# A change to a kernel

A Trainium2 kernel in Tile. Each change is traced through the code before it is run; then its result is given, and at the end why.

## The inputs

From the reference program:

~~~python
D_MODEL = 1024
BATCH = 1
SEQ = 256
DEPTH = 2
MIX_WIDTH = D_MODEL
POOL_WIDTH = MIX_WIDTH // 2
POOL_WINDOWS = (2, 4, 8, 16)
POOL_GROUPS = len(POOL_WINDOWS)
POOL_GC = POOL_WIDTH // POOL_GROUPS
N_HEADS = 4
QK_NOPE = 128
QK_ROPE = 64
V_HEAD = 128
QK_HEAD = QK_NOPE + QK_ROPE
MLA_WIDTH = N_HEADS * V_HEAD
Q_LORA = 384
KV_LORA = 256
ROPE_THETA = 10000.0
SOFTMAX_SCALE = 1.0 / math.sqrt(QK_HEAD)
Q_BLOCK = 128
IN_COLS = POOL_WIDTH + Q_LORA + KV_LORA + QK_ROPE
D_FF = 2816
N_SUBLAYERS = 3
EPS = 1e-6
DEPTH_2 = 1
D_MIX = D_MODEL
D_SSM = D_MIX // 2
D_ATTN = D_MIX - D_SSM
SSM_GROUP = 16
N_SSM_GROUPS = D_SSM // SSM_GROUP
SSM_STATE = 64
DT_MIN = 1e-3
DT_MAX = 1e-1
HEAD_DIM = 64
N_HEADS_2 = D_ATTN // HEAD_DIM
MOBA_BLOCK = 256
MOBA_TOPK = 3
Q_CHUNK = 16
D_FF_2 = -(-8 * D_MODEL // (3 * 256)) * 256
RMS_EPS = 1e-6
_first_inputs = second_inputs
_narrow_inputs = second_inputs
_drawn_inputs = setup_inputs
def setup_inputs(seed=0):
    out = dict(first_inputs(seed))
    for name, value in second_inputs(seed + 1).items():
        if name != "x":
            out[name + "_2"] = value
    return out
def setup_inputs(seed=0):
    import zlib
    import numpy as np
    out = dict(_drawn_inputs(seed))
    spreads = {}
    factors = {'q_a_norm': 3.371, 'ssm_a_re_2': 2.887}
    for name, (base, spread) in spreads.items():
        noise = np.random.default_rng([zlib.crc32(name.encode()), seed]).standard_normal(out[name].shape)
        drawn = base * np.exp(spread * noise) if base else spread * noise
        out[name] = __import__('jax').numpy.asarray(drawn.astype(out[name].dtype))
    for name, factor in factors.items():
        out[name] = (out[name] * factor).astype(out[name].dtype)
    return out
~~~

## The kernel

This version passes the check below. Parts that the changes do not touch are left out, as marked.

~~~python
import math
from contextlib import ExitStack
import numpy as np
import concourse.bass as bass
import concourse.tile as tile
from concourse import mybir
from concourse._compat import with_exitstack
F32 = mybir.dt.float32
F32R = mybir.dt.float32r
I32 = mybir.dt.int32
AF = mybir.ActivationFunctionType
ALU = mybir.AluOpType
AX = mybir.AxisListType
PSUM = bass.MemoryType.PSUM
P = 128
D = 1024
S = 256
F = 2816
NF = F // P
ND = D // P
EPS = 1e-6
NEG = -1.0e30
WCH = 2048
ROWS = {}
_n = 0
for _name, _r in (
    ("c", 8), ("ffn1_norm", 16), ("mix_norm", 16), ("ffn2_norm", 16), ("pool_scale", 8),
    ("q_a_norm", 6), ("kv_a_norm", 4), ("final_norm", 8), ("g_pre_mix_2", 8), ("b_glu_2", 4),
    ("g_ssm_out_2", 4), ("g_attn_out_2", 4), ("g_post_mix_2", 8), ("g_pre_ffn_2", 8),
    ("ssm_d_2", 4), ("ssm_a_re_2", 16), ("ssm_a_im_2", 16), ("ssm_log_dt_2", 16), ("ada_b", 144),
# ... lines 31 to 33 left out
NROWS = -(-_n // P) * P
ADA_PARTS = [(0, 1), (0, 0), (0, 2), (0, 4), (0, 3), (0, 5), (0, 7), (0, 6), (0, 8), (1, 1), (1, 0), (1, 2),
             (1, 4), (1, 3), (1, 5), (1, 7), (1, 6), (1, 8)]
C_ID, C_PERM, C_MASK, C_SEL, C_INV, C_SGN, C_CNT = 0, 128, 256, 640, 644, 645, 646
NCONST = C_CNT + 4 * 16
@with_exitstack
def kernel_body(ctx: ExitStack, tc: tile.TileContext, a: dict, out: bass.AP):
    nc = tc.nc
    dve, act, pool, pe, sp = nc.vector, nc.scalar, nc.gpsimd, nc.tensor, nc.sync
    keep = ctx.enter_context(tc.tile_pool(name="keep", bufs=1))
    wraw = ctx.enter_context(tc.tile_pool(name="wraw", bufs=4))
    whi = ctx.enter_context(tc.tile_pool(name="whi", bufs=3))
    wlo = ctx.enter_context(tc.tile_pool(name="wlo", bufs=2))
    tmp = ctx.enter_context(tc.tile_pool(name="tmp", bufs=2))
    sml = ctx.enter_context(tc.tile_pool(name="sml", bufs=2))
    pm = ctx.enter_context(tc.tile_pool(name="pm", bufs=2, space=PSUM))
    ps = ctx.enter_context(tc.tile_pool(name="ps", bufs=4, space=PSUM))
    early = ExitStack()
    wada = early.enter_context(tc.tile_pool(name="wada", bufs=1))
    def kt(shape, name, dt=F32):
        return keep.tile(shape, dt, name=name, tag=name)
    def big():
        return pm.tile([P, 2, 512], F32, name="pmt", tag="pmt")
    def bank():
        return ps.tile([P, 512], F32, name="pst", tag="pst")
    def mm(o, l, r, st, sp_):
        pe.matmul(o, l, r, start=st, stop=sp_)
    def mm3(o, wh, wl, xh, xl, st, sp_):
        mm(o, wh, xh, st, False)
        mm(o, wh, xl, False, False)
        mm(o, wl, xh, False, sp_)
    cst = kt([P, NCONST], "cst")
    sp.dma_start(cst, a["cst"])
    setup = ExitStack()
    first = setup.enter_context(tc.tile_pool(name="first", bufs=1))
    rows = first.tile([P, NROWS // P, P], F32, name="rows", tag="rows")
    sp.dma_start(rows, a["rows"].rearrange("(b p) c -> p b c", p=P))
    posi = first.tile([P, S], I32, name="posi", tag="posi", bufs=1)
# ... lines 72 to 79 left out
    for b in range(NROWS // P):
        t = bank()
        pe.transpose(t[:, :P], rows[:, b, :], ident)
        act.copy(cols[:, b * P:(b + 1) * P], t[:, :P])
    def col(name, i=0, n=None):
        r0, r = ROWS[name]
        n = r if n is None else n
        return cols[:, r0 + i:r0 + i + n]
    c_act = kt([P, 8], "c_act")
    act.activation(c_act, col("c"), AF.Silu)
    mods = [kt([P, 9, 8], f"mod{l}") for l in range(2)]
    stream = []
    def add_w(src, key):
        stream.append((key, src))
    def add_ada(i):
        for k in range(8):
            stream.append(("ada", i, k))
    ada_state = {}
    def ada_step(e):
        _, g, k = e
        raw = wraw.tile([P, WCH], F32, name="raw", tag="raw")
        sp.dma_start(raw, a["ada_w"][g, k])
        if k == 0:
            ada_state["acc"] = wada.tile([P, WCH], F32, name="adacc", tag="adacc", bufs=1)
# ... lines 104 to 108 left out
        if k < 7:
            return
        pt = bank()
        for s in range(4):
            mm(pt[32 * s:32 * s + 32, :], ones[:, :32], acc[:, s * 512:(s + 1) * 512], True, True)
        row = wada.tile([P, 512], F32, name="adrow", tag="adrow", bufs=1)
        act.copy(row, pt)
        pc = bank()
        for i in range(4):
            mm(pc[:, 4 * i:4 * i + 4], row[:, i * P:(i + 1) * P], sel4, True, True)
        for gi in range(2):
            l, p = ADA_PARTS[2 * g + gi]
# ... lines 121 to 125 left out
                in1=bb.rearrange("p (h i) -> p h i", h=2), op=ALU.add)
    ready = {}
    state = {"i": 0}
    cur = {}
    def pump_one():
        e = stream[state["i"]]
        state["i"] += 1
        if e[0] == "ada":
            ada_step(e)
            return
        key, src = e
        n = 1
        for d_ in src.shape[1:]:
            n *= d_
        raw = wraw.tile([P, WCH], F32, name="raw", tag="raw")
        sp.dma_start(raw[:, :n], src)
        h = whi.tile([P, WCH], F32R, name="whi", tag="whi")
        act.copy(h[:, :n], raw[:, :n])
        lo = wlo.tile([P, WCH], F32R, name="wlo", tag="wlo")
        dve.tensor_tensor(out=lo[:, :n], in0=raw[:, :n], in1=h[:, :n].bitcast(F32), op=ALU.subtract)
        ready[key] = (h, lo)
    AHEAD = 2
    def pump_to(key):
        idx = next(j for j in range(len(stream)) if stream[j][0] == key)
        seen = 0
        tgt = idx + 1
        while tgt < len(stream) and seen < AHEAD:
            if stream[tgt][0] != "ada":
                seen += 1
            tgt += 1
        while state["i"] < tgt:
            pump_one()
    def weight(key, **dims):
        pump_to(key)
        h, lo = ready.pop(key)
        return h, lo
    def mix(wl, al):
        na, nw = len(al), len(wl)
        j = 0
        for i, w in enumerate(wl):
            while j < na and (j * nw) <= i * na:
                stream.append(al[j])
                j += 1
            stream.append(w)
        stream.extend(al[j:])
    def collect(fn, *args):
        k = len(stream)
        fn(*args)
        r = stream[k:]
        del stream[k:]
        return r
    def ffn_gu(tag, w):
        return [((tag, "gu", f), w[f].rearrange("p g k c -> p (g k c)")) for f in range(NF)]
    def ffn_dn(tag, w):
        return [((tag, "dn", d, h), w[d, :, 11 * h:11 * h + 11].rearrange("p f c -> p (f c)"))
                for d in range(ND) for h in range(2)]
    def mix1(l):
        r = [(("m", l, "z", i), a["w_in"][l, i].rearrange("p m k c -> p (m k c)")) for i in range(3)]
        r.append((("m", l, "kv"), a["w_kv_b"][l]))
        r += [(("m", l, "z", i), a["w_in"][l, i].rearrange("p m k c -> p (m k c)")) for i in (3, 4)]
        r += [(("m", l, "q", i), a["w_q_b"][l, i].rearrange("p m k c -> p (m k c)")) for i in range(2)]
        r += [(("m", l, "o", g, i), a["w_out"][l, g, i].rearrange("p m k c -> p (m k c)"))
              for g in range(2) for i in range(2)]
        return r
# ... lines 190 to 216 left out
    mh = kt([P, ND, 258], "mh", F32R)
    ml = kt([P, ND, 258], "ml", F32R)
    pool.memset(mh[:, :, 256:258].bitcast(F32), 0.0)
    pool.memset(ml[:, :, 256:258].bitcast(F32), 0.0)
    def split(hi, lo, src, scale=None):
        if scale is None:
            act.copy(hi, src)
            dve.tensor_tensor(out=lo, in0=src, in1=hi.bitcast(F32), op=ALU.subtract)
        else:
            act.activation(hi, src, AF.Copy, scale=scale)
            dve.scalar_tensor_tensor(out=lo, in0=src, scalar=scale, in1=hi.bitcast(F32),
                                     op0=ALU.mult, op1=ALU.subtract)
    def scaled_gain(name, i, l, part):
        g = sml.tile([P, 8], F32, name="gsc", tag="gsc", bufs=3)
        dve.scalar_tensor_tensor(out=g, in0=mods[l][:, part, :], scalar=1.0, in1=col(name, i, 8),
                                 op0=ALU.add, op1=ALU.mult)
        return g
    def gate_col(l, part, f):
        g = sml.tile([P, 8], F32, name="gate", tag="gate", bufs=3)
        dve.tensor_scalar(out=g, in0=mods[l][:, part, :], scalar1=f, scalar2=None, op0=ALU.mult)
        return g
    def shift_in(l, part):
        act.copy(mh[:, :, 256:257], mods[l][:, part, :].unsqueeze(2))
        dve.tensor_tensor(out=ml[:, :, 256:257], in0=mods[l][:, part, :].unsqueeze(2),
                          in1=mh[:, :, 256:257].bitcast(F32), op=ALU.subtract)
    class SumSq:
        def __init__(self, tag="ssq"):
            self.t = tmp.tile([P, S], F32, name=tag, tag=tag, bufs=2 if tag == "ssq" else 1)
            self.first = True
        def add(self, src, scale=1.0, bias=0.0):
            if self.first:
                act.activation(self.t, src, AF.Square, scale=scale, bias=bias)
                self.first = False
            else:
                q = tmp.tile([P, S], F32, name="sq", tag="sq", bufs=2)
                act.activation(q, src, AF.Square, scale=scale, bias=bias)
                pool.tensor_tensor(out=self.t, in0=self.t, in1=q, op=ALU.add)
        def mean(self, n):
            pt = bank()
            for b in range(2):
                mm(pt[:, b:b + 1], self.t[:, b * P:(b + 1) * P], ones[:, 0:1], True, True)
            v = sml.tile([P, 2], F32, name="msq", tag="msq", bufs=4)
            dve.tensor_scalar(out=v, in0=pt[:, 0:2], scalar1=1.0 / n, scalar2=None, op0=ALU.mult)
            return v
    def rsqrt(v, n=2):
        e = sml.tile([P, n], F32, name="rs_e", tag="rs_e", bufs=4)
        dve.tensor_scalar(out=e, in0=v, scalar1=EPS, scalar2=None, op0=ALU.add)
        u = sml.tile([P, n], F32, name="rs_u", tag="rs_u", bufs=4)
        y = sml.tile([P, n], F32, name="rs_y", tag="rs_y", bufs=6)
        dve.tensor_scalar(out=u.bitcast(I32), in0=e.bitcast(I32), scalar1=1, scalar2=None,
                          op0=ALU.logical_shift_right)
        dve.tensor_scalar(out=y.bitcast(I32), in0=u.bitcast(I32), scalar1=-1.0, scalar2=float(0x5F3759DF),
                          op0=ALU.mult, op1=ALU.add)
        for _ in range(3):
            dve.tensor_tensor(out=u, in0=y, in1=y, op=ALU.mult)
            dve.scalar_tensor_tensor(out=u, in0=u, scalar=-0.5, in1=e, op0=ALU.mult, op1=ALU.mult)
            dve.scalar_tensor_tensor(out=y, in0=u, scalar=1.5, in1=y, op0=ALU.add, op1=ALU.mult)
        return y
    def spread(y):
        dg = tmp.tile([P, S], F32, name="diag", tag="diag", bufs=2)
        for b in range(2):
            dve.tensor_scalar(out=dg[:, b * P:(b + 1) * P], in0=ident, scalar1=y[:, b:b + 1],
                              scalar2=None, op0=ALU.mult)
        pt = bank()
        mm(pt[:, :S], ones, dg, True, True)
        r = tmp.tile([P, S], F32, name="rrep", tag="rrep", bufs=4)
        act.copy(r, pt[:, :S])
        return r
    def over_tokens(r):
        return r.unsqueeze(1).to_broadcast([P, 2, S])
    def ffn_up(tag, r, shifted, gh, gl):
        N = 258 if shifted else 256
        for f in range(NF):
            wh, wl = weight((tag, "gu", f))
            wh = wh.rearrange("p (g k c) -> p g k c", g=2, k=8)
            wl = wl.rearrange("p (g k c) -> p g k c", g=2, k=8)
            pt = big()
            for g in range(2):
                for k in range(8):
                    mm3(pt[:, g, :N], wh[:, g, k], wl[:, g, k], mh[:, k, :N], ml[:, k, :N], k == 0, k == 7)
            t = cur["p"].tile([P, 2, S], F32, name="t_gu", tag="t_gu", bufs=2)
            dve.tensor_tensor(out=t, in0=pt[:, :, :S], in1=over_tokens(r), op=ALU.mult)
            sg = tmp.tile([P, S], F32, name="t_s", tag="t_s", bufs=2)
            gg = cur["p"].tile([P, S], F32, name="t_g", tag="t_g", bufs=2)
            if shifted:
                bc = sml.tile([P, 2], F32, name="bc", tag="bc", bufs=3)
                dve.tensor_copy(bc.unsqueeze(2), pt[:, :, 256:257])
                act.activation(sg, t[:, 0], AF.Silu, bias=bc[:, 0:1])
                dve.scalar_tensor_tensor(out=gg, in0=t[:, 1], scalar=bc[:, 1:2], in1=sg,
                                         op0=ALU.add, op1=ALU.mult)
            else:
                act.activation(sg, t[:, 0], AF.Silu)
                dve.tensor_tensor(out=gg, in0=t[:, 1], in1=sg, op=ALU.mult)
            split(gh[:, f], gl[:, f], gg)
    def ffn_down(tag, gh, gl, after):
        for d in range(ND):
            pt = big()
            for h in range(2):
                wh, wl = weight((tag, "dn", d, h))
                for j in range(11):
                    f = 11 * h + j
                    mm3(pt[:, 0, :S], wh[:, j * P:(j + 1) * P], wl[:, j * P:(j + 1) * P],
                        gh[:, f], gl[:, f], f == 0, f == NF - 1)
            after(d, pt[:, 0, :S])
    def residual(gate, gsc, ssq):
        def after(d, pt):
            dve.scalar_tensor_tensor(out=x[:, d], in0=pt, scalar=gate[:, d:d + 1], in1=x[:, d],
                                     op0=ALU.mult, op1=ALU.add)
            ssq.add(x[:, d])
            split(mh[:, d, :S], ml[:, d, :S], x[:, d], gsc[:, d:d + 1])
        return after
    TWO_PI = 2.0 * math.pi
    PI1 = 6.28125
    PI2 = float(np.float32(np.floor((TWO_PI - PI1) * 2.0 ** 21) / 2.0 ** 21))
    PI3 = float(np.float32(TWO_PI - PI1 - PI2))
    MAGIC = 1.5 * 2.0 ** 23
    HALF = float(np.float32(math.pi / 2))
    PIF = 3.1415925
    def sincos(ang, sin_out, cos_out, shape, pool_):
# ... lines 336 to 343 left out
        dve.tensor_scalar(out=r, in0=r, scalar1=PIF, scalar2=-PIF, op0=ALU.min, op1=ALU.max)
        act.activation(sin_out, r, AF.Sin)
        dve.tensor_scalar(out=k, in0=r, scalar1=-1.0, scalar2=None, op0=ALU.mult)
        dve.tensor_tensor(out=k, in0=k, in1=r, op=ALU.max)
        dve.tensor_scalar(out=k, in0=k, scalar1=-1.0, scalar2=HALF, op0=ALU.mult, op1=ALU.add)
        act.activation(cos_out, k, AF.Sin)
    def exp_(dst, src, n, pool_):
        LN2H = 0.693359375
# ... lines 352 to 368 left out
    xin = first.tile([P, 2, D], F32, name="xin", tag="xin")
    sp.dma_start(xin, a["x"].rearrange("(b p) d -> p b d", p=P))
    for d in range(ND):
        t = bank()
        for b in range(2):
            pe.transpose(t[:, b * P:(b + 1) * P], xin[:, b, d * P:(d + 1) * P], ident)
        act.copy(x[:, d], t[:, :S])
    ssq = SumSq()
    for d in range(ND):
        ssq.add(x[:, d])
    r = spread(rsqrt(ssq.mean(D)))
    while state["i"] < 8:
        pump_one()
    gsc = scaled_gain("ffn1_norm", 0, 0, 1)
    for d in range(ND):
        split(mh[:, d, :S], ml[:, d, :S], x[:, d], gsc[:, d:d + 1])
    shift_in(0, 0)
    cosT = kt([P, S], "cosT")
    sinT = kt([P, S], "sinT")
    def tp(shape):
        return first.tile([P, S], F32, name="ang", tag="ang", bufs=3)
    def rope_tables():
        ang = tp([P, S])
        dve.tensor_copy(ang, posi)
        dve.tensor_scalar(out=ang, in0=ang, scalar1=cst[:, C_INV:C_INV + 1], scalar2=None, op0=ALU.mult)
        sincos(ang, sinT, cosT, [P, S], tp)
        dve.tensor_scalar(out=sinT, in0=sinT, scalar1=cst[:, C_SGN:C_SGN + 1], scalar2=None, op0=ALU.mult)
    LC = 64
    mag = kt([P, 16], "mag")
    w64 = kt([P, 2, 16], "w64")
    c3 = kt([P, 3, 16, 32], "c3")
    ct, st_ = kt([P, 16, LC], "ct"), kt([P, 16, LC], "st")
    def tt(o, i0, i1, op):
        dve.tensor_tensor(out=o, in0=i0, in1=i1, op=op)
    def ssm_tables():
        gp = first
        def t16(shape=None):
            return gp.tile([P, 16], F32, name="t16", tag="t16", bufs=12)
        def n16(name, bufs=1):
            return gp.tile([P, 16], F32, name=name, tag=name, bufs=bufs)
        are, aim = col("ssm_a_re_2"), col("ssm_a_im_2")
        dt_, ang, ex = n16("dt"), n16("th"), n16("ex")
        exp_(dt_, col("ssm_log_dt_2"), 16, t16)
        tt(ang, aim, dt_, ALU.mult)
        tt(ex, are, dt_, ALU.mult)
# ... lines 414 to 432 left out
        cw = gp.tile([P, 2, 16, 32], F32, name="cw", tag="cw")
        sp.dma_start(cw, a["ssm_c_2"])
        ctmp = gp.tile([P, 16, 32], F32, name="ctmp", tag="ctmp")
# ... lines 436 to 483 left out
    def softmax_rows(st, scale, tag):
        sm = cur["p"].tile([P, 384], F32, name="a_sm", tag="a_sm", bufs=2)
        mx = sml.tile([P, 2], F32, name="a_mx", tag="a_mx", bufs=3)
        su = sml.tile([P, 2], F32, name="a_su", tag="a_su", bufs=3)
# ... lines 488 to 500 left out
    def transposed(sm):
        tpz = bank()
        pe.transpose(tpz[:, 0:128], sm[:, 0:128], ident)
        pe.transpose(tpz[:, 128:256], sm[:, 128:256], ident)
        pe.transpose(tpz[:, 256:384], sm[:, 256:384], ident)
        pt = cur["p"].tile([P, 384], F32, name="a_pt", tag="a_pt", bufs=2)
        act.copy(pt, tpz[:, :384])
        return pt
    def mixer(l, r, gate, gsc, ssq_out):
        with tc.tile_pool(name=f"mx{l}", bufs=1) as mp:
            cur["p"] = mp
            def mt(shape, name, dt=F32, bufs=1):
                return mp.tile(shape, dt, name=name, tag=name, bufs=bufs)
            def ztiles(i):
# ... lines 515 to 521 left out
                bc = sml.tile([P, 2], F32, name="bc", tag="bc", bufs=3)
                dve.tensor_copy(bc.unsqueeze(2), pt[:, :, 256:257])
                t = cur["p"].tile([P, 2, S], F32, name="t_gu", tag="t_gu", bufs=2)
                dve.tensor_tensor(out=t, in0=pt[:, :, :S], in1=over_tokens(r), op=ALU.mult)
                return t, bc
            def latent(src, b, g, hi, lo, sq):
                sq.add(src, bias=b)
                f = cur["p"].tile([P, S], F32, name="lat", tag="lat", bufs=2)
                dve.tensor_scalar(out=f, in0=src, scalar1=b, scalar2=g, op0=ALU.add, op1=ALU.mult)
                split(hi, lo, f)
# ... lines 532 to 540 left out
            def rope(src, cosr, sinr, dst):
                pt = bank()
                mm(pt[:, :S], perm, src, True, True)
                t1 = cur["p"].tile([P, S], F32, name="rp1", tag="rp1", bufs=2)
                dve.tensor_tensor(out=t1, in0=pt[:, :S], in1=sinr, op=ALU.mult)
                t2 = cur["p"].tile([P, S], F32, name="rp2", tag="rp2", bufs=2)
                pool.tensor_tensor(out=t2, in0=src, in1=cosr, op=ALU.mult)
                pool.tensor_tensor(out=dst, in0=t1, in1=t2, op=ALU.add)
            t, bc = ztiles(1)
            kr = cur["p"].tile([P, S], F32, name="krf", tag="lat", bufs=2)
# ... lines 551 to 580 left out
            for i in range(2):
                t, bc = ztiles(3 + i)
                for j in range(2):
# ... lines 584 to 595 left out
                    pool.tensor_tensor(out=run[:, :16], in0=run[:, :16], in1=cst[:, c0:c0 + 16], op=ALU.mult)
                    dve.scalar_tensor_tensor(out=df[:, g], in0=run, scalar=1.0 / w, in1=u,
                                             op0=ALU.mult, op1=ALU.subtract)
            qn = mt([P, 4, S], "qn")
# ... lines 600 to 603 left out
            for i in range(2):
                wh, wl = weight(("m", l, "q", i))
                for m in range(3):
                    mq = 3 * i + m
                    pt = bank()
                    for k in range(3):
                        o = (m * 3 + k) * P
                        mm3(pt[:, :S], wh[:, o:o + P], wl[:, o:o + P], qh[:, k], ql[:, k], k == 0, k == 2)
                    if mq < 4:
                        dve.tensor_tensor(out=qn[:, mq], in0=pt[:, :S], in1=qrep, op=ALU.mult)
                    else:
                        qf = cur["p"].tile([P, S], F32, name="lat", tag="lat", bufs=2)
                        act.copy(qf, pt[:, :S])
                        rope(qf, cosq, sinq, qr[:, mq - 4])
            ph, pl = mh[:, 0:4, :S], ml[:, 0:4, :S]
            for g in range(4):
                pt = bank()
                mm(pt[:, :S], pw[:, g], df[:, g], True, True)
                split(ph[:, g], pl[:, g], pt[:, :S], col("pool_scale", 4 * l + g, 1))
            oh, ol = mt([P, 4, S], "oh", F32R), mt([P, 4, S], "ol", F32R)
            scale = 1.0 / math.sqrt(192.0)
            for h in range(4):
                st = bank()
                hp = 64 * (h % 2)
                qq, kk = qr[hp:hp + 64, h // 2], krope[hp:hp + 64]
                mm(st[:, 0:P], qn[:, h, 0:P], kn[:, h, 0:P], True, False)
                mm(st[:, 0:P], qq[:, 0:P], kk[:, 0:P], False, True)
                mm(st[:, P:384], qn[:, h, P:S], kn[:, h], True, False)
                mm(st[:, P:384], qq[:, P:S], kk, False, True)
                pt = transposed(softmax_rows(st, scale, "m"))
                po = bank()
                mm(po[:, :S], vt[:, 0, h * P:(h + 1) * P], pt[:, 0:S], True, False)
                mm(po[:, P:S], vt[:, 1, h * P:(h + 1) * P], pt[:, S:384], False, True)
                split(oh[:, h], ol[:, h], po[:, :S])
            for g, (sh_, sl_) in enumerate(((ph, pl), (oh, ol))):
                after = residual(gate, gsc, ssq_out)
                for i in range(2):
                    wh, wl = weight(("m", l, "o", g, i))
                    for m in range(4):
                        d = 4 * i + m
                        pt = bank()
                        for k in range(4):
                            o = (m * 4 + k) * P
                            mm3(pt[:, :S], wh[:, o:o + P], wl[:, o:o + P], sh_[:, k], sl_[:, k], k == 0, k == 3)
                        if g == 0:
                            dve.scalar_tensor_tensor(out=x[:, d], in0=pt[:, :S], scalar=gate[:, d:d + 1],
                                                     in1=x[:, d], op0=ALU.mult, op1=ALU.add)
                        else:
                            after(d, pt[:, :S])
    rope_tables()
    ssm_tables()
    setup.close()
    for l in range(2):
        for which in (1, 2):
            tag = f"f{which}{l}"
            with tc.tile_pool(name="g" + tag, bufs=1) as gp:
                cur["p"] = gp
                gh = gp.tile([P, NF, S], F32R, name="gh", tag="gh")
                gl = gp.tile([P, NF, S], F32R, name="gl", tag="gl")
                ffn_up(tag, r, True, gh, gl)
                last = which == 2 and l == 1
                if which == 1:
                    gate, gsc = gate_col(l, 2, 0.5), scaled_gain("mix_norm", 8 * l, l, 4)
                else:
                    gate = gate_col(l, 8, 0.5)
                    if not last:
                        gsc = scaled_gain("ffn1_norm", 8, 1, 1)
                    else:
                        gsc = sml.tile([P, 8], F32, name="gsc", tag="gsc", bufs=3)
                        dve.tensor_tensor(out=gsc, in0=col("final_norm"), in1=col("g_pre_mix_2"), op=ALU.mult)
                ssq = SumSq()
                after = residual(gate, gsc, ssq)
                if last:
                    ssf = SumSq("ssf")
                    base = after
                    def after(d, pt, base=base, ssf=ssf):
                        base(d, pt)
                        ssf.add(x[:, d], scale=col("final_norm", d, 1))
                ffn_down(tag, gh, gl, after)
            if not last:
                shift_in(l if which == 1 else 1, 3 if which == 1 else 0)
                r = spread(rsqrt(ssq.mean(D)))
            if which == 1:
                gate, gsc = gate_col(l, 5, 1.0), scaled_gain("ffn2_norm", 8 * l, l, 7)
                ssq = SumSq()
                mixer(l, r, gate, gsc, ssq)
                shift_in(l, 6)
                r = spread(rsqrt(ssq.mean(D)))
    r1 = rsqrt(ssq.mean(D))
    m2 = ssf.mean(D)
    t = sml.tile([P, 2], F32, name="r1sq", tag="r1sq", bufs=1)
    dve.tensor_tensor(out=t, in0=r1, in1=r1, op=ALU.mult)
    dve.tensor_tensor(out=t, in0=t, in1=m2, op=ALU.mult)
    rrcol = rsqrt(t)
    dve.tensor_tensor(out=rrcol, in0=rrcol, in1=r1, op=ALU.mult)
    rr = spread(rrcol)
    r1rep = spread(r1)
    early.close()
    with tc.tile_pool(name="b2", bufs=1) as mp:
        cur["p"] = mp
        def mt(shape, name, dt=F32, bufs=1):
            return mp.tile(shape, dt, name=name, tag=name, bufs=bufs)
        def ztiles2(i):
            wh, wl = weight(("b", "z", i))
            wh = wh.rearrange("p (m k c) -> p m k c", m=2, k=8)
            wl = wl.rearrange("p (m k c) -> p m k c", m=2, k=8)
            pt = big()
            for m in range(2):
                for k in range(8):
                    mm3(pt[:, m, :S], wh[:, m, k], wl[:, m, k], mh[:, k, :S], ml[:, k, :S], k == 0, k == 7)
            return pt[:, :, :S]
        u_ = mt([P, 4, S], "u")
        for i in range(2):
            dve.tensor_tensor(out=u_[:, 2 * i:2 * i + 2], in0=ztiles2(i), in1=over_tokens(rr), op=ALU.mult)
        ys = mt([P, 4, S], "ys")
        ysh, ysl = mh[:, 0:4, :S], ml[:, 0:4, :S]
        bw = mt([P, 4, 2, P], "bw")
        sp.dma_start(bw, a["ssm_b_2"])
        NCH = S // LC
        def ssm_tile(jt):
            j0 = slice(4 * jt, 4 * jt + 4)
            v = mt([P, 2, 4, NCH, LC], "v", bufs=2)
            for jj in range(4):
                j = 4 * jt + jj
                pb = bank()
                us = u_[32 * jj:32 * jj + 32, jt]
                for c in range(2):
                    pe.matmul(pb[:, c * S:(c + 1) * S], bw[32 * jj:32 * jj + 32, jt, c], us,
                              start=True, stop=True, tile_position=(32 * jj, 0))
                pb4 = pb.rearrange("p (c h s) -> p c h s", c=2, h=NCH)
                cj = ct[:, j].unsqueeze(1).unsqueeze(1).to_broadcast([P, 2, NCH, LC])
                sj = st_[:, j].unsqueeze(1).unsqueeze(1).to_broadcast([P, 2, NCH, LC])
# ... lines 736 to 742 left out
            for h in range(NCH):
                for jj in range(4):
                    for c in range(2):
                        j = 4 * jt + jj
                        dve.tensor_tensor_scan(v[:, c, jj, h], mag[:, j:j + 1].to_broadcast([P, LC]),
                                               v[:, c, jj, h], 0.0 if ini is None else ini[:, c, jj:jj + 1],
                                               ALU.mult, ALU.add)
                if h == NCH - 1:
# ... lines 751 to 755 left out
                ini = mt([P, 2, 4], "ini", bufs=2)
                tt(ini[:, 0], i1[:, 0], i2[:, 1], ALU.subtract)
                tt(ini[:, 1], i1[:, 1], i2[:, 0], ALU.add)
            po = bank()
            for jj in range(4):
                j = 4 * jt + jj
                cj = ct[:, j].unsqueeze(1).unsqueeze(1).to_broadcast([P, 2, NCH, LC])
# ... lines 763 to 768 left out
                for i, (w, o) in enumerate(((0, q1[:, 0]), (1, q2[:, 1]), (2, q2[:, 0]), (2, q1[:, 1]))):
                    pe.matmul(po[32 * jj:32 * jj + 32, :S], c3[:, w, j], o, start=i == 0, stop=i == 3,
                              tile_position=(0, 32 * jj))
            yp = mt([P, S], "lat", bufs=2)
            dve.scalar_tensor_tensor(out=yp, in0=u_[:, jt], scalar=col("ssm_d_2", jt, 1), in1=po[:, :S],
                                     op0=ALU.mult, op1=ALU.add)
            act.activation(ys[:, jt], yp, AF.Gelu_apprx_tanh)
        for jt in range(4):
            ssm_tile(jt)
        qk = mt([P, 8, S], "qk")
        for i in range(4):
            dve.tensor_tensor(out=qk[:, 2 * i:2 * i + 2], in0=ztiles2(2 + i), in1=over_tokens(rr), op=ALU.mult)
        vt = mt([P, 2, 512], "vt2")
        pv = big()
        for i in range(2):
            wh, wl = weight(("b", "v", i))
            for b in range(2):
                for kk in range(4):
                    k = 4 * i + kk
                    xh, xl = mh[:, k, b * P:(b + 1) * P], ml[:, k, b * P:(b + 1) * P]
                    o = kk * 512
                    mm(pv[:, b], xh, wh[:, o:o + 512], k == 0, False)
                    mm(pv[:, b], xl, wh[:, o:o + 512], False, False)
                    mm(pv[:, b], xh, wl[:, o:o + 512], False, k == 7)
        for b in range(2):
            act.activation(vt[:, b], pv[:, b], AF.Copy, scale=rrcol[:, b:b + 1])
        for jt in range(4):
            split(ysh[:, jt], ysl[:, jt], ys[:, jt])
        for d in range(ND):
            dve.scalar_tensor_tensor(out=x[:, d], in0=x[:, d], scalar=col("final_norm", d, 1), in1=r1rep,
                                     op0=ALU.mult, op1=ALU.mult)
        oh, ol = mt([P, 4, S], "oh2", F32R), mt([P, 4, S], "ol2", F32R)
        ssa = SumSq("ssk")
        for hp in range(4):
            po = bank()
            for i in range(2):
                h = 2 * hp + i
                rows_ = slice(64 * i, 64 * i + 64)
                q_, k_ = qk[rows_, hp], qk[rows_, 4 + hp]
                st = bank()
                mm(st[:, 0:P], q_[:, 0:P], k_[:, 0:P], True, True)
                mm(st[:, P:384], q_[:, P:S], k_, True, True)
                pt = transposed(softmax_rows(st, 0.125, "b"))
                pe.matmul(po[rows_, :S], vt[:, 0, h * 64:h * 64 + 64], pt[:, 0:S], start=True, stop=False,
                          tile_position=(0, 64 * i))
                pe.matmul(po[rows_, P:S], vt[:, 1, h * 64:h * 64 + 64], pt[:, S:384], start=False, stop=True,
                          tile_position=(0, 64 * i))
            ssa.add(po[:, :S])
            split(oh[:, hp], ol[:, hp], po[:, :S], col("g_attn_out_2", hp, 1))
        ra = spread(rsqrt(ssa.mean(512)))
        y = mt([P, 8, S], "qk")
        def out_half(g, sh_, sl_, fin):
            for i in range(2):
                wh, wl = weight(("b", "o", g, i))
                for m in range(4):
                    d = 4 * i + m
                    pt = bank()
                    for k in range(4):
                        o = (m * 4 + k) * P
                        mm3(pt[:, :S], wh[:, o:o + P], wl[:, o:o + P], sh_[:, k], sl_[:, k], k == 0, k == 3)
                    fin(d, pt[:, :S])
        out_half(1, oh, ol, lambda d, pt: dve.tensor_tensor(out=y[:, d], in0=pt, in1=ra, op=ALU.mult))
        wh, wl = weight(("b", "glu"))
        yh, yl = mh[:, 4:8, :S], ml[:, 4:8, :S]
        sss = SumSq("ssk")
        for e in range(4):
            pt = bank()
            for k in range(4):
                o = (e * 4 + k) * P
                mm3(pt[:, :S], wh[:, o:o + P], wl[:, o:o + P], ysh[:, k], ysl[:, k], k == 0, k == 3)
            sg = tmp.tile([P, S], F32, name="t_s", tag="t_s", bufs=2)
            act.activation(sg, pt[:, :S], AF.Sigmoid, bias=col("b_glu_2", e, 1))
            yo = cur["p"].tile([P, S], F32, name="lat", tag="lat", bufs=2)
            dve.tensor_tensor(out=yo, in0=ys[:, e], in1=sg, op=ALU.mult)
            sss.add(yo)
            split(yh[:, e], yl[:, e], yo, col("g_ssm_out_2", e, 1))
        rs = spread(rsqrt(sss.mean(512)))
        ssy = SumSq()
        def fin(d, pt):
            t = cur["p"].tile([P, S], F32, name="lat", tag="lat", bufs=2)
            dve.tensor_tensor(out=t, in0=pt, in1=rs, op=ALU.mult)
            dve.tensor_tensor(out=y[:, d], in0=y[:, d], in1=t, op=ALU.add)
            ssy.add(y[:, d])
        out_half(0, yh, yl, fin)
        rp = spread(rsqrt(ssy.mean(D)))
        ssq = SumSq()
        for d in range(ND):
            t = cur["p"].tile([P, S], F32, name="lat", tag="lat", bufs=2)
            dve.scalar_tensor_tensor(out=t, in0=y[:, d], scalar=col("g_post_mix_2", d, 1), in1=rp,
                                     op0=ALU.mult, op1=ALU.mult)
            dve.tensor_tensor(out=x[:, d], in0=x[:, d], in1=t, op=ALU.add)
            ssq.add(x[:, d])
            split(mh[:, d, :S], ml[:, d, :S], x[:, d], col("g_pre_ffn_2", d, 1))
        r = spread(rsqrt(ssq.mean(D)))
    with tc.tile_pool(name="gf3", bufs=1) as gp:
        cur["p"] = gp
        gh = gp.tile([P, NF, S], F32R, name="gh", tag="gh")
        gl = gp.tile([P, NF, S], F32R, name="gl", tag="gl")
        xt = gp.tile([P, 2, D], F32, name="xt", tag="xt")
        gpost = gp.tile([P, D], F32, name="gpost", tag="gpost")
        sp.dma_start(gpost, a["g_post_ffn_2"].to_broadcast([P, D]))
        ffn_up("f3", r, False, gh, gl)
        for b in range(2):
            for dg in range(2):
                t = bank()
                for i in range(4):
                    d = 4 * dg + i
                    pe.transpose(t[:, i * P:(i + 1) * P], x[:, d, b * P:(b + 1) * P], ident)
                act.copy(xt[:, b, dg * 512:(dg + 1) * 512], t)
        sq4 = sml.tile([P, 2, 2], F32, name="sq4", tag="sq4", bufs=1)
        accs = []
        for h in range(2):
            pt = big()
            accs.append(pt)
            for i in range(6):
                wh, wl = weight(("f3", "dn", h, i))
                for j in range(min(4, NF - 4 * i)):
                    f = 4 * i + j
                    for b in range(2):
                        xh, xl = gh[:, f, b * P:(b + 1) * P], gl[:, f, b * P:(b + 1) * P]
                        o = j * 512
                        mm(pt[:, b], xh, wh[:, o:o + 512], f == 0, False)
                        mm(pt[:, b], xl, wh[:, o:o + 512], False, False)
                        mm(pt[:, b], xh, wl[:, o:o + 512], False, f == NF - 1)
            for b in range(2):
                jk = gp.tile([P, 512], F32, name="jk", tag="t_gu", bufs=2)
                act.activation(jk, pt[:, b], AF.Square, accum_out=sq4[:, b, h:h + 1])
        ms = sml.tile([P, 2], F32, name="ms", tag="ms", bufs=1)
        dve.tensor_tensor(out=ms, in0=sq4[:, :, 0], in1=sq4[:, :, 1], op=ALU.add)
        dve.tensor_scalar(out=ms, in0=ms, scalar1=1.0 / D, scalar2=None, op0=ALU.mult)
        rf = rsqrt(ms)
        ov = out.rearrange("(b p) d -> p b d", p=P)
        for h in range(2):
            hs = slice(h * 512, h * 512 + 512)
            for b in range(2):
                t = gp.tile([P, 512], F32, name="fo", tag="t_gu", bufs=2)
                dve.scalar_tensor_tensor(out=t, in0=accs[h][:, b], scalar=rf[:, b:b + 1], in1=gpost[:, hs],
                                         op0=ALU.mult, op1=ALU.mult)
                dve.tensor_tensor(out=xt[:, b, hs], in0=xt[:, b, hs], in1=t, op=ALU.add)
                sp.dma_start(ov[:, b, hs], xt[:, b, hs])
def _const_table():
    t = np.zeros((P, NCONST), np.float32)
# ... lines 911 to 926 left out
def _tiles(w, order):
    K = w.shape[0]
    w = w[:, order] if order is not None else w
    M = w.shape[1]
    return w.reshape(K // P, P, M // P, P).transpose(2, 1, 0, 3)
def _pairs(t, n):
    m, p, k, c = t.shape
    return np.ascontiguousarray(t.reshape(m // n, n, p, k, c).transpose(0, 2, 1, 3, 4))
# ... lines 935 to 950 left out
    def gu(g, u):
        return np.ascontiguousarray(np.stack([_tiles(g, None), _tiles(u, None)], axis=2))
    def dn(w):
        return np.ascontiguousarray(_tiles(w, None))
# ... lines 955 to 972 left out
    def wo(w):
        t = _tiles(w, None).reshape(2, 4, P, 2, 4, P)
        return np.ascontiguousarray(t.transpose(3, 0, 2, 1, 4, 5))
# ... lines 976 to 993 left out
def kernel(**inputs):
    import concourse.bacc as _bacc
    from concourse.bass_utils import run_bass_kernel_spmd as _run
    arrays = _layout({n: np.asarray(v) for n, v in inputs.items()})
    nc = _bacc.Bacc("TRN2", target_bir_lowering=False, num_devices=1)
    aps = {n: nc.dram_tensor(f"in_{n}_dram", v.shape, mybir.dt.from_np(v.dtype), kind="ExternalInput").ap()
           for n, v in arrays.items()}
    out = nc.dram_tensor("out_0_dram", (S, D), F32, kind="ExternalOutput").ap()
    with tile.TileContext(nc) as tc:
        kernel_body(tc, aps, out)
    res = _run(nc, [{f"in_{n}_dram": v for n, v in arrays.items()}], core_ids=[0])
    return res.results[0]["out_0_dram"].reshape(1, S, D)
~~~

## The check

Each version is built for the chip and then run in the instruction-level simulator with its race detector on. The run must end, and the outputs must be finite and agree with the reference within bounds. A version can fail by a data race, a semaphore race, a deadlock, NaN or inf, wrong values, a read of memory that it has not written, or a refusal by the build. The simulator fills memory that was never written with NaN and refuses most reads of bytes that still belong to an earlier tile. Tile gives a tile its slot at its first write; tiles of one tag take their slots in the order in which the code first writes them, while other ready work may be reordered; a deadlock over slots is found when the kernel is built.

## Change 1, to the kernel above

~~~diff
--- before.py
+++ after.py
@@ -46,22 +46,25 @@
     wlo = ctx.enter_context(tc.tile_pool(name="wlo", bufs=2))
     tmp = ctx.enter_context(tc.tile_pool(name="tmp", bufs=2))
     sml = ctx.enter_context(tc.tile_pool(name="sml", bufs=2))
-    pm = ctx.enter_context(tc.tile_pool(name="pm", bufs=2, space=PSUM))
-    ps = ctx.enter_context(tc.tile_pool(name="ps", bufs=4, space=PSUM))
+    cur = {}
     early = ExitStack()
+    cur["pm"] = early.enter_context(tc.tile_pool(name="pm", bufs=2, space=PSUM))
+    cur["ps"] = early.enter_context(tc.tile_pool(name="ps", bufs=4, space=PSUM))
     wada = early.enter_context(tc.tile_pool(name="wada", bufs=1))
     def kt(shape, name, dt=F32):
         return keep.tile(shape, dt, name=name, tag=name)
     def big():
-        return pm.tile([P, 2, 512], F32, name="pmt", tag="pmt")
-    def bank():
-        return ps.tile([P, 512], F32, name="pst", tag="pst")
-    def mm(o, l, r, st, sp_):
-        pe.matmul(o, l, r, start=st, stop=sp_)
-    def mm3(o, wh, wl, xh, xl, st, sp_):
-        mm(o, wh, xh, st, False)
-        mm(o, wh, xl, False, False)
-        mm(o, wl, xh, False, sp_)
+        return cur["pm"].tile([P, 2, 512], F32, name="pmt", tag="pmt")
+    def bank(tag="pst", bufs=None):
+        return cur["ps"].tile([P, 512], F32, name=tag, tag=tag, bufs=bufs)
+    def two():
+        return cur["ps"].tile([P, 2, S], F32, name="two", tag="two", bufs=3)
+    def mm(o, l, r, st, sp_, shared=False):
+        pe.matmul(o, l, r, start=st, stop=sp_, skip_group_check=shared)
+    def mm3(o, wh, wl, xh, xl, st, sp_, shared=False):
+        mm(o, wh, xh, st, False, shared)
+        mm(o, wh, xl, False, False, shared)
+        mm(o, wl, xh, False, sp_, shared)
     cst = kt([P, NCONST], "cst")
     sp.dma_start(cst, a["cst"])
     setup = ExitStack()
@@ -126,7 +129,6 @@
                 in1=bb.rearrange("p (h i) -> p h i", h=2), op=ALU.add)
     ready = {}
     state = {"i": 0}
-    cur = {}
     def pump_one():
         e = stream[state["i"]]
         state["i"] += 1
@@ -290,10 +292,11 @@
             wh, wl = weight((tag, "gu", f))
             wh = wh.rearrange("p (g k c) -> p g k c", g=2, k=8)
             wl = wl.rearrange("p (g k c) -> p g k c", g=2, k=8)
-            pt = big()
+            pt = big() if shifted else two()
             for g in range(2):
                 for k in range(8):
-                    mm3(pt[:, g, :N], wh[:, g, k], wl[:, g, k], mh[:, k, :N], ml[:, k, :N], k == 0, k == 7)
+                    mm3(pt[:, g, :N], wh[:, g, k], wl[:, g, k], mh[:, k, :N], ml[:, k, :N],
+                        k == 0 and (shifted or g == 0), k == 7, not shifted)
             t = cur["p"].tile([P, 2, S], F32, name="t_gu", tag="t_gu", bufs=2)
             dve.tensor_tensor(out=t, in0=pt[:, :, :S], in1=over_tokens(r), op=ALU.mult)
             sg = tmp.tile([P, S], F32, name="t_s", tag="t_s", bufs=2)
@@ -373,16 +376,16 @@
         for b in range(2):
             pe.transpose(t[:, b * P:(b + 1) * P], xin[:, b, d * P:(d + 1) * P], ident)
         act.copy(x[:, d], t[:, :S])
-    ssq = SumSq()
-    for d in range(ND):
-        ssq.add(x[:, d])
-    r = spread(rsqrt(ssq.mean(D)))
-    while state["i"] < 8:
+    while state["i"] < 10:
         pump_one()
     gsc = scaled_gain("ffn1_norm", 0, 0, 1)
     for d in range(ND):
         split(mh[:, d, :S], ml[:, d, :S], x[:, d], gsc[:, d:d + 1])
     shift_in(0, 0)
+    ssq = SumSq()
+    for d in range(ND):
+        ssq.add(x[:, d])
+    r = spread(rsqrt(ssq.mean(D)))
     cosT = kt([P, S], "cosT")
     sinT = kt([P, S], "sinT")
     def tp(shape):
@@ -615,11 +618,6 @@
                         qf = cur["p"].tile([P, S], F32, name="lat", tag="lat", bufs=2)
                         act.copy(qf, pt[:, :S])
                         rope(qf, cosq, sinq, qr[:, mq - 4])
-            ph, pl = mh[:, 0:4, :S], ml[:, 0:4, :S]
-            for g in range(4):
-                pt = bank()
-                mm(pt[:, :S], pw[:, g], df[:, g], True, True)
-                split(ph[:, g], pl[:, g], pt[:, :S], col("pool_scale", 4 * l + g, 1))
             oh, ol = mt([P, 4, S], "oh", F32R), mt([P, 4, S], "ol", F32R)
             scale = 1.0 / math.sqrt(192.0)
             for h in range(4):
@@ -635,21 +633,28 @@
                 mm(po[:, :S], vt[:, 0, h * P:(h + 1) * P], pt[:, 0:S], True, False)
                 mm(po[:, P:S], vt[:, 1, h * P:(h + 1) * P], pt[:, S:384], False, True)
                 split(oh[:, h], ol[:, h], po[:, :S])
+            ph, pl = mh[:, 0:4, :S], ml[:, 0:4, :S]
+            pt = big().rearrange("p b (h s) -> p (b h) s", h=2)
+            for g in range(4):
+                mm(pt[:, g], pw[:, g], df[:, g], True, True)
+                split(ph[:, g], pl[:, g], pt[:, g], col("pool_scale", 4 * l + g, 1))
             for g, (sh_, sl_) in enumerate(((ph, pl), (oh, ol))):
                 after = residual(gate, gsc, ssq_out)
                 for i in range(2):
                     wh, wl = weight(("m", l, "o", g, i))
                     for m in range(4):
                         d = 4 * i + m
-                        pt = bank()
+                        if m % 2 == 0:
+                            pb = big()
+                        pt = pb[:, m % 2, :S]
                         for k in range(4):
                             o = (m * 4 + k) * P
-                            mm3(pt[:, :S], wh[:, o:o + P], wl[:, o:o + P], sh_[:, k], sl_[:, k], k == 0, k == 3)
+                            mm3(pt, wh[:, o:o + P], wl[:, o:o + P], sh_[:, k], sl_[:, k], k == 0, k == 3)
                         if g == 0:
-                            dve.scalar_tensor_tensor(out=x[:, d], in0=pt[:, :S], scalar=gate[:, d:d + 1],
+                            dve.scalar_tensor_tensor(out=x[:, d], in0=pt, scalar=gate[:, d:d + 1],
                                                      in1=x[:, d], op0=ALU.mult, op1=ALU.add)
                         else:
-                            after(d, pt[:, :S])
+                            after(d, pt)
     rope_tables()
     ssm_tables()
     setup.close()
@@ -699,6 +704,7 @@
     rr = spread(rrcol)
     r1rep = spread(r1)
     early.close()
+    cur["ps"] = ctx.enter_context(tc.tile_pool(name="ps2", bufs=2, space=PSUM))
     with tc.tile_pool(name="b2", bufs=1) as mp:
         cur["p"] = mp
         def mt(shape, name, dt=F32, bufs=1):
@@ -707,11 +713,11 @@
             wh, wl = weight(("b", "z", i))
             wh = wh.rearrange("p (m k c) -> p m k c", m=2, k=8)
             wl = wl.rearrange("p (m k c) -> p m k c", m=2, k=8)
-            pt = big()
+            pt = two()
             for m in range(2):
                 for k in range(8):
-                    mm3(pt[:, m, :S], wh[:, m, k], wl[:, m, k], mh[:, k, :S], ml[:, k, :S], k == 0, k == 7)
-            return pt[:, :, :S]
+                    mm3(pt[:, m], wh[:, m, k], wl[:, m, k], mh[:, k, :S], ml[:, k, :S], m == k == 0, k == 7, True)
+            return pt
         u_ = mt([P, 4, S], "u")
         for i in range(2):
             dve.tensor_tensor(out=u_[:, 2 * i:2 * i + 2], in0=ztiles2(i), in1=over_tokens(rr), op=ALU.mult)
@@ -725,7 +731,7 @@
             v = mt([P, 2, 4, NCH, LC], "v", bufs=2)
             for jj in range(4):
                 j = 4 * jt + jj
-                pb = bank()
+                pb = bank("pb", 2)
                 us = u_[32 * jj:32 * jj + 32, jt]
                 for c in range(2):
                     pe.matmul(pb[:, c * S:(c + 1) * S], bw[32 * jj:32 * jj + 32, jt, c], us,
@@ -756,7 +762,7 @@
                 ini = mt([P, 2, 4], "ini", bufs=2)
                 tt(ini[:, 0], i1[:, 0], i2[:, 1], ALU.subtract)
                 tt(ini[:, 1], i1[:, 1], i2[:, 0], ALU.add)
-            po = bank()
+            po = bank("po", 1)
             for jj in range(4):
                 j = 4 * jt + jj
                 cj = ct[:, j].unsqueeze(1).unsqueeze(1).to_broadcast([P, 2, NCH, LC])
@@ -779,7 +785,7 @@
         for i in range(4):
             dve.tensor_tensor(out=qk[:, 2 * i:2 * i + 2], in0=ztiles2(2 + i), in1=over_tokens(rr), op=ALU.mult)
         vt = mt([P, 2, 512], "vt2")
-        pv = big()
+        pv = [two(), two()]
         for i in range(2):
             wh, wl = weight(("b", "v", i))
             for b in range(2):
@@ -787,11 +793,11 @@
                     k = 4 * i + kk
                     xh, xl = mh[:, k, b * P:(b + 1) * P], ml[:, k, b * P:(b + 1) * P]
                     o = kk * 512
-                    mm(pv[:, b], xh, wh[:, o:o + 512], k == 0, False)
-                    mm(pv[:, b], xl, wh[:, o:o + 512], False, False)
-                    mm(pv[:, b], xh, wl[:, o:o + 512], False, k == 7)
+                    mm(pv[b].rearrange("p a b -> p (a b)"), xh, wh[:, o:o + 512], k == 0, False)
+                    mm(pv[b].rearrange("p a b -> p (a b)"), xl, wh[:, o:o + 512], False, False)
+                    mm(pv[b].rearrange("p a b -> p (a b)"), xh, wl[:, o:o + 512], False, k == 7)
         for b in range(2):
-            act.activation(vt[:, b], pv[:, b], AF.Copy, scale=rrcol[:, b:b + 1])
+            act.activation(vt[:, b], pv[b].rearrange("p a b -> p (a b)"), AF.Copy, scale=rrcol[:, b:b + 1])
         for jt in range(4):
             split(ysh[:, jt], ysl[:, jt], ys[:, jt])
         for d in range(ND):
@@ -822,22 +828,26 @@
                 wh, wl = weight(("b", "o", g, i))
                 for m in range(4):
                     d = 4 * i + m
-                    pt = bank()
+                    if m % 2 == 0:
+                        pb = two()
+                    pt = pb[:, m % 2]
                     for k in range(4):
                         o = (m * 4 + k) * P
-                        mm3(pt[:, :S], wh[:, o:o + P], wl[:, o:o + P], sh_[:, k], sl_[:, k], k == 0, k == 3)
-                    fin(d, pt[:, :S])
+                        mm3(pt, wh[:, o:o + P], wl[:, o:o + P], sh_[:, k], sl_[:, k], k == 0 and m % 2 == 0, k == 3, True)
+                    fin(d, pt)
         out_half(1, oh, ol, lambda d, pt: dve.tensor_tensor(out=y[:, d], in0=pt, in1=ra, op=ALU.mult))
         wh, wl = weight(("b", "glu"))
         yh, yl = mh[:, 4:8, :S], ml[:, 4:8, :S]
         sss = SumSq("ssk")
         for e in range(4):
-            pt = bank()
+            if e % 2 == 0:
+                pb = two()
+            pt = pb[:, e % 2]
             for k in range(4):
                 o = (e * 4 + k) * P
-                mm3(pt[:, :S], wh[:, o:o + P], wl[:, o:o + P], ysh[:, k], ysl[:, k], k == 0, k == 3)
+                mm3(pt, wh[:, o:o + P], wl[:, o:o + P], ysh[:, k], ysl[:, k], k == 0 and e % 2 == 0, k == 3, True)
             sg = tmp.tile([P, S], F32, name="t_s", tag="t_s", bufs=2)
-            act.activation(sg, pt[:, :S], AF.Sigmoid, bias=col("b_glu_2", e, 1))
+            act.activation(sg, pt, AF.Sigmoid, bias=col("b_glu_2", e, 1))
             yo = cur["p"].tile([P, S], F32, name="lat", tag="lat", bufs=2)
             dve.tensor_tensor(out=yo, in0=ys[:, e], in1=sg, op=ALU.mult)
             sss.add(yo)
@@ -878,7 +888,7 @@
         sq4 = sml.tile([P, 2, 2], F32, name="sq4", tag="sq4", bufs=1)
         accs = []
         for h in range(2):
-            pt = big()
+            pt = [bank("pb", 2) if h == 0 else two().rearrange("p a b -> p (a b)") for _ in range(2)]
             accs.append(pt)
             for i in range(6):
                 wh, wl = weight(("f3", "dn", h, i))
@@ -887,12 +897,12 @@
                     for b in range(2):
                         xh, xl = gh[:, f, b * P:(b + 1) * P], gl[:, f, b * P:(b + 1) * P]
                         o = j * 512
-                        mm(pt[:, b], xh, wh[:, o:o + 512], f == 0, False)
-                        mm(pt[:, b], xl, wh[:, o:o + 512], False, False)
-                        mm(pt[:, b], xh, wl[:, o:o + 512], False, f == NF - 1)
+                        mm(pt[b], xh, wh[:, o:o + 512], f == 0, False)
+                        mm(pt[b], xl, wh[:, o:o + 512], False, False)
+                        mm(pt[b], xh, wl[:, o:o + 512], False, f == NF - 1)
             for b in range(2):
                 jk = gp.tile([P, 512], F32, name="jk", tag="t_gu", bufs=2)
-                act.activation(jk, pt[:, b], AF.Square, accum_out=sq4[:, b, h:h + 1])
+                act.activation(jk, pt[b], AF.Square, accum_out=sq4[:, b, h:h + 1])
         ms = sml.tile([P, 2], F32, name="ms", tag="ms", bufs=1)
         dve.tensor_tensor(out=ms, in0=sq4[:, :, 0], in1=sq4[:, :, 1], op=ALU.add)
         dve.tensor_scalar(out=ms, in0=ms, scalar1=1.0 / D, scalar2=None, op0=ALU.mult)
@@ -902,7 +912,7 @@
             hs = slice(h * 512, h * 512 + 512)
             for b in range(2):
                 t = gp.tile([P, 512], F32, name="fo", tag="t_gu", bufs=2)
-                dve.scalar_tensor_tensor(out=t, in0=accs[h][:, b], scalar=rf[:, b:b + 1], in1=gpost[:, hs],
+                dve.scalar_tensor_tensor(out=t, in0=accs[h][b], scalar=rf[:, b:b + 1], in1=gpost[:, hs],
                                          op0=ALU.mult, op1=ALU.mult)
                 dve.tensor_tensor(out=xt[:, b, hs], in0=xt[:, b, hs], in1=t, op=ALU.add)
                 sp.dma_start(ov[:, b, hs], xt[:, b, hs])
~~~

### Trace

1. Hunks, in order.
- Pools: `pm` and `ps` move into `early` and are held in `cur`. `bank` takes a tag and bufs. `two()` is a `[P, 2, S]` tile with 3 slots. `mm`/`mm3` gain `shared`, passed as `skip_group_check`.
- `cur = {}` moves up.
- `ffn_up`: `two()` when not shifted, one start per tile.
- Prologue: 10 stream entries instead of 8, and the sum of squares goes after the split.
- Mixer: the pooling product moves after attention into one `big()`; the output projection uses half of a `big()` per `d`.
- After `early.close()`: a pool `ps2`, bufs=2.
- `ztiles2`, v, `out_half`, glu use `two()`; `ssm_tile` uses tags `pb` (2) and `po` (1).
- Final down projection: `pb` twice for h=0, `two()` twice for h=1.

2. Bank count. Before `early.close()` the tags are `pmt`, 2 slots of 4 KiB (4 banks), and `pst`, 4 slots of one bank: 8 banks. `two()` runs there only if `shifted` is false, and the loop over `l` passes `True`. Afterwards: `pst` 2, `two` 3 (2·256·4 = 2048 bytes, one bank), `pb` 2, `po` 1. That is 8 banks, exactly the PSUM size. No printed call of `big()` remains after the close: `ztiles2`, `pv`, f3 `ffn_up` and `accs` all left it. So `cur["pm"]`, by then closed, is not used again.

3. Does the close lose live data? The last uses of the old pools are `rr = spread(rrcol)` and `r1rep = spread(r1)`, whose `act.copy(r, pt[:, :S])` moves the result to SBUF tiles in `tmp`. No PSUM tile made before the close is named after it. `ps2` is entered on `ctx` after `early` is gone, so the PSUM stack order holds. Tile orders the new tiles behind accessors of the old ones. `wada` already closed at this line, so no `ada` step lies beyond it.

4. Names. `cur` is now made before `bank` can be called, and the first transposes, which use `bank()`, come later. `bufs=None` with pool bufs=2 leaves `pst` at the pool's count. `pb` in the mixer, in `out_half` and in the glu loop is set at even `m` or `e` before use, and index 0 is even.

5. Shared bank in f3 `ffn_up`. For g=0, k=0 the first `mm` has start true: the Trainium skill's PSUM page says it clears the written-bits of the whole 2 KiB bank over the written quadrants. Columns 0..255 are then set and accumulate through k=7. For g=1, k=0, `k == 0 and (shifted or g == 0)` is false: columns 256..511 have clear bits, so the first product overwrites and the next 23 add. No second start clears g=0, and both halves are right. All 128 partitions are written, so no quadrant keeps an old bit.

6. The same in `ztiles2`: `m == k == 0` parses as `m == k and k == 0`, true only at m=0, k=0. In `out_half`, m=0 and m=2 take a fresh `two()` and start; m=1 and m=3 do not. In glu, e=0 and e=2 start. Does `fin(d, pt)` for m=0, a VectorE read, meet the PE writes of m=1 in that bank? Tile serializes two engines on one bank of a tensor, so the write is held back. The glu sigmoid on ScalarE is covered likewise.

7. v product. `pv = [two(), two()]`, each viewed as `[P, 512]`: one whole bank per b. For i=0, b=0, kk=0, k=0 starts; b=1 starts its own bank; k=7 stops. Two of the three `two` slots are held, and nothing else requests `two` until both activations have read them.

8. Question: does `pst` with 2 slots deadlock in the second attention? Tiles take slots at first write: `st` (i=0), `tpz` (i=0), `po`, `st` (i=1), `tpz` (i=1). `st` frees once `softmax_rows` has read it (its middle is left out, but `sm` is what is transposed); `tpz` frees after `act.copy(pt, ...)`. `po` first gets written after that copy, so a slot is free. At i=1 `po` holds one slot, `st` takes the other, frees it, and `tpz` takes it and frees it. The last matmuls into `po` need only the SBUF `pt`. The next hp's `st` has that free slot. At most two are needed at once, with slots taken from a free pool, so there is no cycle. Outside attention, `mean` and `spread` hold one short tile each.

9. `ssm_tile`: `pb` with 2 slots is read by the rotation (partly left out) and released; row tiles jj and jj+2 share a slot but only through that release. Within one `pb` both c use the same row tile. `po` with 1 slot is read by `yp` before the next jt writes it; it depends on nothing that a later `po` produces.

10. Final down projection. h=0 takes both `pb` slots, last used in `ssm_tile`; h=1 takes two of three `two` slots, free once `ffn_up` has ended. All four stay until the output loop. The x transposes use `pst`. No later `pb` or `two` is wanted, so holding them blocks nothing. `accs[h][b]` is `[P, 512]`, matching `gpost[:, hs]` and `jk`.

11. Mixer pooling. `big()` as `"p b (h s) -> p (b h) s"` gives `[P, 4, 256]`; g=0,1 in bank 0, g=2,3 in bank 1. Each is one product with start and stop. g=1's start clears bits, not g=0's data, and nothing adds to g=0 later, so `pt[:, 0]` stays whole. Its ScalarE and VectorE reads are serialized with g=1's write. The move puts the writes of `mh[:, 0:4]` after attention, whose printed lines use `qn`, `kn`, `qr`, `krope`, `vt`, not `mh`. `df` and `pw` have no later writer in the printed lines.

12. Mixer output projection: `pb[:, m % 2, :S]` puts m=0 and m=1 in separate banks, each with its own start at k=0. For g=1 `after` rewrites `mh` while its operands are `oh`, `ol`; the g=0 readers of `mh` are tracked as earlier readers.

13. Prologue. Entries 8 and 9 are pumped early; the stream's order is left out. If they are weights, they fill 2 of 3 `whi` and 2 of 2 `wlo` slots with no release awaited, so the later VectorE splits are not blocked. If they are ada steps, they use `wraw` and `adacc` alone. `x` is written before both the split and the sum of squares, and `r` is still made before `ffn_up`.

14. Weighing. No fault was followed to a failure. The riskiest access is `pst` in the second attention with only two slots, closed by `act.copy(pt, tpz[:, :384])`, which frees the second slot before `po` or the next `st` needs it. Next are the shared banks, closed by the single start per tile. The forecast is that the version passes.

Verdict before the run: it passes the check (chance of passing: 84 in 100).

### Result

The version passed the check.

## Why change 1 passed

A near version deadlocked:

~~~text
DeadlockException: Deadlock detected!
Tile two_14885 (needed by I-14895, InstMatmult from kernel.py::63) is waiting for a slot of tag 'two' (without tag= or offset=, a tile's tag is its name) of pool 'ps2' (bufs=3); all of that tag's slots are held by two_14710, two_14711, two_14884.
Tile wlo_14890 (needed by I-14891, InstTensorTensor from kernel.py::147) is waiting for a slot of tag 'wlo' (without tag= or offset=, a tile's tag is its name) of pool 'wlo' (bufs=2); all of that tag's slots are held by wlo_14836, wlo_14866.
[cut]
~~~

From that version to this one (the hunks that bear on the fault; 5 others are left out):

~~~diff
--- before.py
+++ after.py
@@ -889,5 +889,5 @@
         accs = []
         for h in range(2):
-            pt = [two().rearrange("p a b -> p (a b)") for _ in range(2)]
+            pt = [bank("pb", 2) if h == 0 else two().rearrange("p a b -> p (a b)") for _ in range(2)]
             accs.append(pt)
             for i in range(6):
~~~

The easiest place to break is `accs`. Four accumulators, two per `h`, each one bank, stay live until `scalar_tensor_tensor(out=t, in0=accs[h][b], ...)`, which needs `rf` and so the squares of both halves. No slot among the four can be released early.

The near version took all four from `two()`, which has `bufs=3`. Its message shows `two_14710`, `two_14711` and `two_14884` holding the tag while `two_14885` waits: likely both tiles of h=0 and the first of h=1. The `wlo` entry is likely a consequence: matmuls held behind the stuck one release no weights.

The line `bank("pb", 2) if h == 0 else two()...` splits the demand into two `pb` and two of three `two` slots. `pb` was last used in `ssm_tile`, and `yp` of `ssm_tile` precedes all this, so both slots are idle. The pool stays at 2+3+2+1 = 8 banks.

The deciding rule, from the message, is that a tag's tiles live at once may not exceed its `bufs`. The `skip_group_check` hunks do not bear on that wait. The build found the deadlock, so the near version gave no program.

The trace in hindsight. Step 10 decided it: "All four stay until the output loop", with two from each tag, is the exact count the near version violated. Recounted: 2 of 2 `pb`, 2 of 3 `two`, 8 banks in `ps2`, and 23 adds after the overwrite in step 5 (8 times 3 less 1). Step 14 put the risk on `pst` in the second attention; the near run broke at `accs` instead. Step 3 rested on how Tile orders a reused pool, step 13 on the left-out stream order, and steps 8 and 9 on partly left-out lines. The trace never tested whether the start-less groups marked by `skip_group_check` are accepted. The pass settles these in the simulator; on a chip, not run.

To carry over. When PSUM tags are shrunk or merged, count, for each tag, the tiles that stay live together until a late reader, such as accumulators awaiting a norm over all of them, and compare that count with `bufs`.
